# A change to a kernel

A Trainium2 kernel in raw Bass. Each change is traced through the code before it is run; then its result is given, and at the end why.

## The inputs

From the reference program:

~~~python
D_MODEL = 1024
BATCH = 1
SEQ = 256
DEPTH = 2
MEM_LEN = 256
BRANCH_WIDTH = D_MODEL // 2
N_BRANCH = 4
RWKV_HEAD_DIM = 64
RWKV_HEADS = BRANCH_WIDTH // RWKV_HEAD_DIM
RWKV_LORA = 64
RWKV_GN_EPS = 64e-5
MLA_NOPE = 64
MLA_ROPE = 32
MLA_V = 64
MLA_HEADS = BRANCH_WIDTH // MLA_V
MLA_Q_LORA = 3 * D_MODEL // 8
MLA_KV_LORA = D_MODEL // 4
ROPE_THETA = 10000.0
Q_BLOCK = 128
CONV_KERNEL = 31
XATTN_HEADS = 4
XATTN_HEAD_DIM = BRANCH_WIDTH // XATTN_HEADS
DEEPNORM_ALPHA = (2.0 * DEPTH) ** 0.25
DEEPNORM_BETA = (8.0 * DEPTH) ** -0.25
LN_EPS = 1e-5
RMS_EPS = 1e-6
MASK_VALUE = -1e30
RWKV_SHIFT_COLS = 3 * BRANCH_WIDTH + 2 * RWKV_LORA
SPLIT_SIZES = (
    RWKV_SHIFT_COLS, BRANCH_WIDTH,
    MLA_Q_LORA, MLA_KV_LORA, MLA_ROPE, BRANCH_WIDTH,
    2 * BRANCH_WIDTH, BRANCH_WIDTH,
    BRANCH_WIDTH, BRANCH_WIDTH,
    N_BRANCH * D_MODEL,
)
SPLIT_POINTS = tuple(int(s) for s in np.cumsum(SPLIT_SIZES)[:-1])
IN_COLS = int(sum(SPLIT_SIZES))
CTX_LEN = 256
def setup_inputs(seed=0):
    out = dict(first_inputs(seed))
    for name, value in second_inputs(seed + 1).items():
        if name != "x":
            out[name + "_2"] = value
    return out
def setup_inputs(seed=0):
    import zlib
    import numpy as np
    out = dict(_drawn_inputs(seed))
    spreads = {}
    factors = {'mem': 6.805,
     'b_gate': 8.0,
     'rwkv_w2': 8.0,
     'rwkv_a0': 8.0,
     'rwkv_a2': 2.935,
     'rwkv_k_k': 8.0,
     'rwkv_k_a': 8.0,
     'rwkv_lnx_g': 8.0,
     'rwkv_lnx_b': 8.0,
     'mla_q_norm': 8.0,
     'mla_w_uq': 4.362,
     'mla_kv_norm': 8.0,
     'mla_w_ukv': 3.08,
     'conv_b': 8.0,
     'conv_ln_g': 8.0,
     'conv_ln_b': 8.0,
     'xattn_w_mem_kv': 6.552,
     'b_mod_2': 2.957,
     'g_pre_2': 8.0,
     'g_post_2': 8.0,
     'na_rpb_2': 8.0,
     'swa_sink_2': 8.0}
    for name, (base, spread) in spreads.items():
        noise = np.random.default_rng([zlib.crc32(name.encode()), seed]).standard_normal(out[name].shape)
        drawn = base * np.exp(spread * noise) if base else spread * noise
        out[name] = __import__('jax').numpy.asarray(drawn.astype(out[name].dtype))
    for name, factor in factors.items():
        out[name] = (out[name] * factor).astype(out[name].dtype)
    return out
~~~

## The kernel

This version passes the check below. Parts that the changes do not touch are left out, as marked.

~~~python
import math
from contextlib import ExitStack
import numpy as np
import concourse.bass as bass
from concourse import mybir
F32 = mybir.dt.float32
F32R = mybir.dt.float32r
I32 = mybir.dt.int32
ALU = mybir.AluOpType
ACT = mybir.ActivationFunctionType
AX = mybir.AxisListType
P = 128
D = 1024
KD = D // P
T = 256
NT = T // P
DEPTH = 2
W = 512
KW = W // P
# ... lines 20 to 29 left out
def feeds(*names):
    for name in names:
        PANEL[name] = len(PANEL)
def turn(bank, *names):
    for name in names:
        USE[name] = (bank, TURNS[bank])
        TURNS[bank] += 1
def stream_of_a_layer():
    def rows(w):
        feeds(*[("mod", 4 * w + n) for n in range(4)])
        for b in range(2):
# ... lines 41 to 98 stand in the diff
DECAY = math.exp(-0.5)
U_CV, U_CG, U_QL, U_KVL, U_PE, U_XQ = 0, 4, 8, 11, 13, 14
U_R, U_K, U_V, U_L = 18, 22, 26, 30
U_GR, U_GM, U_GC, U_GX = 32, 36, 40, 44
N_UNITS = 48
# ... lines 104 to 157 left out
def first_model(nc, io, x_tok, mod, out=None):
    with ExitStack() as ctx:
# ... lines 160 to 163 left out
        hT = sb("hT", [P, N_UNITS, T])
# ... lines 165 to 170 left out
        brT = sb("brT", [P, 4 * KW, T])
# ... lines 172 to 177 left out
        ext = sb("ext", [P, 15, T])
# ... lines 179 to 183 left out
        bank = ctx.enter_context(nc.psum_tensor("m1_bank", [P, 8, 512], F32))
# ... lines 185 to 190 left out
        def v(name, i=0, rows=slice(0, P)):
            return vec[rows, VEC1[name] + i:VEC1[name] + i + 1]
        def A(i):
            return bank[:, 2 + i, :]
        ident = c("ident")
        eps6, eps5, eps_gn, eps_ln = (small[:, n:n + 1] for n in range(180, 184))
        ln_rows = hT[:, 20:28, :].rearrange("p u t -> p (u t)")
        mrow = ext[:, 10:14, :].rearrange("p k t -> p (k t)")
# ... lines 199 to 202 left out
        lat_sq, lat_n = ext[:, 0:5, :], ext[:, 5:10, :]
        lat_std, lat_var, lat_tmp = hT[:, 4:6, :], hT[:, 6:8, :], ext[:, 0:2, :]
# ... lines 205 to 208 left out
        conv_sq = hT[:, U_CV:U_CV + 4, :]
        pm, sw, sa = units(0, 13), units(13, 4), units(17, 4)
        cum, Pi, Pn, Pp = units(21, 4), units(25, 4), units(29, 4), units(33, 4)
        kk, k2, rsq = units(37, 4), units(41, 4), units(45, 4)
        AR = wk(49, 16).rearrange("p (g i s t) -> p g i s t", g=4, i=2, s=4)
        Bf, Kf = units(65, 4), units(69, 4)
        Btm = hT[:, 14:18, :].rearrange("p u t -> p (u t)").rearrange("p (i c) -> p i c", c=W)
        Ktm = hT[:, 18:22, :].rearrange("p u t -> p (u t)").rearrange("p (i c) -> p i c", c=W)
        Vtm = hT[:, 22:26, :].rearrange("p u t -> p (u t)").rearrange("p (i c) -> p i c", c=W)
        bv = hT[:, 26:30, :]
        S = hT[:, 30:32, :].rearrange("p n (g v) -> p n g v", g=4)
        X = hT[:, 36:44, :].rearrange("p u t -> p (u t)").rearrange("p (i h s c) -> p i h s c", i=NT, h=HEADS, s=2)
# ... lines 221 to 225 left out
        UX = wk(32, 4).rearrange("p (s h c) -> p s h c", s=2, h=HEADS)
        UA, UV = wk(32, 2), wk(34, 2)
        MT = wk(36, 4).rearrange("p (c g k) -> p c g k", c=2, g=4)
        Y = hT[:, 44:48, :].rearrange("p u t -> p (u t)").rearrange("p (i c) -> p i c", c=W)
# ... lines 230 to 236 stand in the diff
            "xT_ps xT_sb xT_split high_in split_in branches_read mem_in conv_h conv_pad conv_sg conv_acc mean_ps cen_in csq_in var_ps "
            "cstd_in cnorm conv_act conv_done lat_sq_in lat_ps lat_std lat_n_in q_ps k_ps v_ps q_sb rope_in v_sb kpe_in "
            "sc_ps sm_in exp_in p_in pt_ps pt_sb o_ps o_done ang_in trig_in mixed tanh_in wa_ps wa_in "
            "kk_in ksq_in knorm_ps knorm_in rwkv_f tm_ps tm_in rk_in bonus_ps prod_ps prod_in pow_ps0 pow_ps1 pow_dve0 pow_dve1 pow_act0 pow_act1 "
# ... lines 241 to 276 left out
        def _(pe):
# ... lines 278 to 280 left out
            with pe.Fori(0, DEPTH) as l:
# ... lines 282 to 289 left out
                def mod_rows(w):
                    for v in range(2 * w, 2 * w + 2):
                        for half in range(2):
                            wt = panel(("mod", 2 * v + half)).rearrange("p (k c) -> p k c", c=512)
                            if half == 0:
                                out = free(("row", v))
                            for k in range(4):
                                last = mm(out[32 * k:32 * k + 32, :], cact[:, 4 * half + k, :], wt[:, k, :],
                                          start=(half == 0), stop=(half == 1))
                            last.then_inc(s["panel_used"], 1)
                def mod_columns(w):
                    for v in range(2 * w, 2 * w + 2):
                        b, k = USE[("row", v)]
                        pe.wait_ge(bank_free[b], l * TURNS[b] + k + 2)
                    out = free(("col", w))
                    for u in range(8):
                        last = mm(out[:, 2 * u:2 * u + 2], mrow[:, u * P:(u + 1) * P], c("sum4", 2), start=True, stop=True)
                    last.then_inc(s["mcol_ps"], 1)
                def gate(q, p):
                    w = panel(("gate", q, p)).rearrange("p (u k c) -> p u k c", u=2, k=KD)
                    out = free(("gate", q, p))
                    for u in range(2):
                        for k in range(KD):
                            last = mm(out[:, u * T:(u + 1) * T], w[:, u, k, :], xF[:, k, :], start=(k == 0), stop=(k == KD - 1))
                    last.then_inc(s["panel_used"], 1)
                def branch(q):
                    w = panel(("branch", q)).rearrange("p (u k c) -> p u k c", u=4, k=KW)
                    for u in range(4):
                        if u % 2 == 0:
                            out = free(("branch", q, u // 2))
                        for k in range(KW):
                            last = mm(out[:, (u % 2) * T:(u % 2 + 1) * T], w[:, u, k, :], brT[:, (q // 2) * 4 + k, :],
                                      start=(k == 0), stop=(k == KW - 1))
                    last.then_inc(s["panel_used"], 1)
# ... lines 324 to 364 left out
                for n in range(24):
# ... lines 366 to 376 left out
                            last = mm(A(0)[:, 0:T], c("ones"), conv[:, k, :], start=(k == 0), stop=(k == KW - 1))
                        last.then_inc(s["mean_ps"], 1)
                    if n == 21:
                        pe.wait_ge(s["csq_in"], l + 1)
# ... lines 381 to 391 stand in the diff
                        for b in range(24)]
                w_uk = w29[:, 1024:2048].rearrange("p (k h c) -> p k h c", k=2, h=HEADS)
                for h in range(HEADS):
                    if h == 2:
# ... lines 396 to 401 left out
                    elif h == 6:
                        last.then_inc(s["panel_used"], 1)
                for h in range(HEADS):
                    if h == 4:
                        pe.wait_ge(s["q_sb"], 2 * l + 1)
                        pe.wait_ge(s["rope_in"], 2 * l + 1)
                    out = A((5, 0, 1, 2)[h // 2])[0:64, (h % 2) * T:(h % 2 + 1) * T]
                    for k in range(2):
# ... lines 410 to 416 stand in the diff
                panel(("lat", 3))
                for i in range(NT):
                    for k in range(2):
                        last = mm(A(3 + i), lat_n[:, 3 + k, i * P:(i + 1) * P], w[:, k * W:(k + 1) * W],
# ... lines 421 to 424 left out
                for a in range(4):
# ... lines 426 to 431 left out
                    for h in range(nh):
                        out = A(h // 2)[:, (h % 2) * T:(h % 2 + 1) * T]
                        if a < 2:
                            last = mm(out, qf[0:96, h, i * P:(i + 1) * P], kf[0:96, h, :], start=True, stop=True)
                        else:
# ... lines 437 to 459 stand in the diff
                    for h in range(nh):
                        for kt in range(2):
                            if a < 2:
                                last = mm(A(4)[(h % 2) * 64:(h % 2 + 1) * 64, (h // 2) * P:(h // 2 + 1) * P],
                                          vm[:, kt, h * 64:(h + 1) * 64], probT[:, 2 * h + kt, :],
                                          start=(kt == 0), stop=(kt == 1))
                            else:
# ... lines 467 to 476 stand in the diff
                    rows = slice(half * 64, half * 64 + 64)
                    for k in range(KW):
# ... lines 479 to 501 stand in the diff
                        pe.wait_ge(s["tm_in"], 4 * l + 1)
                    for i in range(NT):
                        for k in range(KW):
                            last = transpose(A((2 * n) % 4 + i)[:, k * P:(k + 1) * P], src[:, k, i * P:(i + 1) * P])
# ... lines 506 to 508 left out
                for k in range(KW):
                    last = mm(A(4 + k // 2)[:, (k % 2) * T:(k % 2 + 1) * T], c("head_ones"), rsq[:, k, :],
# ... lines 511 to 526 left out
                for i in range(NT):
# ... lines 528 to 531 left out
                    for g in range(4):
# ... lines 533 to 535 left out
                        rhs = AR[:, g, i, :, :].rearrange("p s t -> p (s t)")
                        mm(A(b), Bf[:, g, i * P:(i + 1) * P], rhs, start=True, stop=True)
                        mm(A(b + 1), Kf[:, g, i * P:(i + 1) * P], rhs, start=True, stop=True)
                        for par in range(2):
# ... lines 540 to 549 stand in the diff
                        heads4(q, ND, NTD, 3 * q + 1).then_inc(pow_ps[q], 1)
                    for h in range(HEADS):
                        last = mm(A(5)[:, h * 64:(h + 1) * 64], MKT[:, h, :], Vtm[:, i, h * 64:(h + 1) * 64],
                                  start=True, stop=True)
# ... lines 554 to 581 left out
                    for q in range(2):
                        pe.wait_ge(pow_dve[q], k * dve_n[q] + 8)
                        for h in range(4 * q, 4 * q + 4):
                            last = mm(A(3 * q)[:, (h % 4) * P:(h % 4 + 1) * P], U[:, h, :],
# ... lines 586 to 594 stand in the diff
                    for g in range(4):
                        for ch in chunks:
                            rows = slice(64 * ch, 64 * ch + 64)
                            last = mm(A(1 + ch)[:, g * P:(g + 1) * P], UA[rows, g * P:(g + 1) * P],
                                      Btm[rows, i, g * P:(g + 1) * P], start=True, stop=True)
# ... lines 600 to 605 left out
                    for ch in chunks:
                        rows = slice(64 * ch, 64 * ch + 64)
                        for h in range(HEADS):
                            at = slice(h * 64, (h + 1) * 64)
                            out_ = A(4 + ch)[64 * (h % 2):64 * (h % 2) + 64, (h // 2) * 64:(h // 2 + 1) * 64]
                            mm(out_, Btm[rows, i, at], UV[rows, at], start=h < 2, stop=False, skip_group_check=True)
                            mm(out_, Ktm[rows, i, at], Vtm[rows, i, at], start=False, stop=False, skip_group_check=True)
                    for h in range(HEADS):
# ... lines 614 to 620 stand in the diff
                        rows = slice(64 * ch, 64 * ch + 64)
                        pe.wait_ge(s["st_in"], 4 * l + n1 + 1)
                        if n1 < 3:
                            for g in range(4):
# ... lines 625 to 627 left out
                               start=False, stop=True, skip_group_check=True).then_inc(s["st_ps"], 1)
                        if ch == 0:
                            pe.wait_ge(s["zt_in"], k + 1)
                        for h in range(HEADS):
# ... lines 632 to 639 stand in the diff
                        last = transpose(A(4 + k // 2)[:, (k % 2) * T + i * P:(k % 2) * T + (i + 1) * P],
                                         Y[:, i, k * P:(k + 1) * P])
                last.then_inc(s["yt_ps"], 1)
                gate(1, 1)
                pe.wait_ge(s["rw_done"], l + 1)
                branch(0)
                branch(1)
# ... lines 647 to 657 left out
        def _(act):
# ... lines 659 to 665 left out
            a_(cact[:, :, 0:2], cin[:, :, :], ACT.Silu).then_inc(s["c_act"], 1)
            with act.Fori(0, DEPTH) as l:
                def used(name):
                    act.wait_ge(s["panel_used"], l * PANELS1 + PANEL[name] + 1)
                def mod_rows(w):
                    for v in range(2 * w, 2 * w + 2):
                        used(("mod", 2 * v + 1))
                        b = USE[("row", v)][0]
                        a_(mrow[:, (v % 2) * 512:(v % 2 + 1) * 512], bank[:, b, :], ACT.Copy).then_inc(bank_free[b], 1)
                def mod_columns(w):
                    act.wait_ge(s["mcol_ps"], l * PAIRS + w + 1)
                    b = USE[("col", w)][0]
                    a_(mod[:, bass.ds(l * 144 + 16 * w, 16)], bank[:, b, 0:16], ACT.Copy).then_inc(bank_free[b], 1)
                def gate(q, p):
                    t = MERGE_ORDER.index(q)
                    if p == 0 and t >= 2:
                        act.wait_ge(s["merged"], 8 * l + t - 1)
                    used(("gate", q, p))
                    for u in range(2):
                        at = q * 4 + p * 2 + u
                        last = a_(sgate(t)[:, 2 * p + u, :], bank[:, p, u * T:(u + 1) * T], ACT.Tanh,
                                  bias=half_b[:, at:at + 1], scale=0.5)
                    last.then_inc(bank_free[p], 1)
                    if p == 1:
                        act.drain()
                        act.sem_inc(s["sig_in"], 1)
# ... lines 692 to 713 left out
                for n in range(24):
# ... lines 715 to 717 left out
                    a_(hT[:, 2 * n:2 * n + 2, :], bank[:, n % 2, :].rearrange("p (u t) -> p u t", t=T),
                       ACT.Copy if n < 16 else ACT.Silu).then_inc(bank_free[n % 2], 1)
                    if 2 * n + 2 == U_CG + 4:
                        act.drain()
                        a_(hT[:, U_CG:U_CG + 4, :], hT[:, U_CG:U_CG + 4, :], ACT.Sigmoid).then_inc(s["conv_sg"], 1)
                    if n == 6:
                        act.drain()
                        a_(lat_sq, hT[:, U_QL:U_QL + 5, :], ACT.Square).then_inc(s["lat_sq_in"], 1)
# ... lines 726 to 730 left out
                        last.then_inc(s["lat_std"], 1)
                    if n == 20:
                        act.wait_ge(s["cen_in"], l + 1)
                        a_(conv_sq, conv, ACT.Square).then_inc(s["csq_in"], 1)
# ... lines 735 to 747 stand in the diff
                last.then_inc(s["conv_act"], 1)
                for n in range(2):
                    act.wait_ge(s["q_ps"], 2 * l + n + 1)
# ... lines 751 to 753 left out
                    last.then_inc(s["q_sb"], 1)
                for n in range(2):
                    act.wait_ge(s["k_ps"], 2 * l + n + 1)
# ... lines 757 to 763 stand in the diff
                last.then_inc(s["v_sb"], 1)
# ... lines 765 to 772 stand in the diff
                        last = a_(prob[:, h * T:(h + 1) * T], src, ACT.Exp, bias=small[:, h:h + 1], scale=sc,
                                  accum_out=small[:, 8 + h:9 + h])
                    last.then_inc(s["exp_in"], 1)
                    if a == 0:
# ... lines 777 to 797 stand in the diff
                for k in range(KW):
                    last = a_(sa[:, k, :], A(2 + k // 2)[:, (k % 2) * T:(k % 2 + 1) * T], ACT.Sigmoid, bias=v("a0", k))
# ... lines 800 to 818 stand in the diff
                        last = a_(dst[:, i, :], A((2 * n) % 4 + i), ACT.Copy)
                    last.then_inc(s["tm_in"], 1)
                act.wait_ge(s["tm_ps"], 4 * l + 4)
                for par in range(2):
                    last = a_(X[:, :, par::2, 0, :], A(2 + par).rearrange("p (i g c) -> p i g c", i=NT, g=4), ACT.Copy)
                last.then_inc(s["tm_in"], 1)
                def four(x):
                    return x.rearrange("p (h t) -> p h t", t=P)
# ... lines 827 to 836 stand in the diff
                        act.wait_ge(pow_ps[q], k * 9 + 2)
                        a_(mats(0, 2, 3)[:, :, hs[q], :], bank[:, 2 + 3 * q:4 + 3 * q, :].rearrange("p b (h t) -> p b h t", t=P),
                           ACT.Copy).then_inc(pow_act[q], 1)
                    for q in range(2):
# ... lines 841 to 863 stand in the diff
                              bias=v("lnx_b", k), scale=v("lnx_g", k))
                last.then_inc(s["yaff_in"], 1)
                gate(1, 1)
# ... lines 867 to 871 left out
        def _(dve):
# ... lines 873 to 906 left out
            with dve.Fori(0, DEPTH) as l:
# ... lines 908 to 913 left out
                def merge(q):
                    t = MERGE_ORDER.index(q)
                    u0 = 4 * (q % 2)
                    dve.wait_ge(s["sig_in"], 8 * l + t + 1)
                    dve.wait_ge(s["panel_used"], l * PANELS1 + PANEL[("branch", q)] + 1)
                    for j in range(2):
                        to = mg[:, u0 + 2 * j:u0 + 2 * j + 2, :] if t < 2 else sgate(t)[:, 2 * j:2 * j + 2, :]
                        V.scalar_tensor_tensor(to, sgate(t)[:, 2 * j:2 * j + 2, :], 1.0, bank[:, j, :].rearrange("p (u t) -> p u t", t=T),
                                               ALU.add, ALU.mult).then_inc(bank_free[j], 1)
                    dve.drain()
                    if t >= 2:
                        V.tensor_tensor(mg[:, u0:u0 + 4, :], mg[:, u0:u0 + 4, :], sgate(t), ALU.add)
                        dve.drain()
                    dve.sem_inc(s["merged"], 1)
# ... lines 928 to 931 left out
                V.tensor_tensor(padded[:, :, CONV_K - 1:], hT[:, U_CV:U_CV + 4, :], hT[:, U_CG:U_CG + 4, :], ALU.mult)\
# ... lines 933 to 953 left out
                V.reciprocal(lat_std, lat_std)
                refine(dve, V, lat_std, lat_var, lat_tmp)
                for j in range(5):
                    g = v("q_norm", j) if j < 3 else v("kv_norm", j - 3)
                    last = V.scalar_tensor_tensor(lat_n[:, j, :], hT[:, U_QL + j, :], g, lat_std[:, j // 3, :],
# ... lines 959 to 967 left out
                V.reciprocal(padded[:, 1, 0:T], padded[:, 0, 0:T])
# ... lines 969 to 972 left out
                V.tensor_tensor(kpe_tmp[lo, 0, :], hT[hi, U_PE, :], sinb[hi, :], ALU.mult)
                V.tensor_tensor(kpe_tmp[lo, 1, :], hT[lo, U_PE, :], cosb[lo, :], ALU.mult)
# ... lines 975 to 991 left out
                V.tensor_tensor(brT[:, 8:12, :], conv, hT[:, U_GC:U_GC + 4, :], ALU.mult).then_inc(s["conv_done"], 1)
                for a in range(4):
# ... lines 994 to 1008 left out
                        V.tensor_scalar(small[:, 0:4], small[:, 0:4], 128 ** -0.5, None, ALU.mult).then_inc(s["sm_in"], 1)
                    dve.wait_ge(s["exp_in"], 4 * l + a + 1)
                    V.reciprocal(small[:, 16:16 + nh], small[:, 8:8 + nh])
# ... lines 1012 to 1019 stand in the diff
                                    hT[:, gu:gu + 4, i * P:(i + 1) * P], ALU.mult).then_inc(s["o_done"], 1)
                n13 = M_L + 1
                V.tensor_tensor(pm[:, :, 1:T], hT[:, U_R:U_R + n13, 0:T - 1], hT[:, U_R:U_R + n13, 1:T], ALU.subtract)
                V.tensor_scalar(pm[:, :, 0:1], hT[:, U_R:U_R + n13, 0:1], -1.0, None, ALU.mult)
                dve.drain()
                for u in [M_L] + list(range(M_L)):
                    last = V.scalar_tensor_tensor(pm[:, u, :], pm[:, u, :], v("mu", u), hT[:, U_R + u, :], ALU.mult, ALU.add)
# ... lines 1027 to 1029 left out
                for k in range(KW):
                    last = V.tensor_scalar(kk[:, k, :], pm[:, M_K + k, :], v("k_k", k), None, ALU.mult)
                last.then_inc(s["kk_in"], 1)
                V.memset(AR[0:64, :, :, 1, :], 0.0)
# ... lines 1034 to 1061 stand in the diff
                dve.drain()
                for n in range(EXP_TERMS - 2, 0, -1):
# ... lines 1064 to 1069 stand in the diff
                dve.drain()
                V.tensor_tensor(Pp, cum, Pn, ALU.subtract)
                dve.drain()
                for k in range(KW):
                    V.tensor_tensor_scan(Pi[:, k, :], Pn[:, k, :], Pp[:, k, :], 0.0, ALU.mult, ALU.add)
                dve.drain()
                V.tensor_copy(Pp[:, :, 1:T], Pi[:, :, 0:T - 1])
                V.reciprocal(Pn, Pi)
# ... lines 1078 to 1080 left out
                V.tensor_tensor(Kf, k2, Pn, ALU.mult)
                V.tensor_tensor(Pn, sa, Pn, ALU.mult)
                dve.drain()
                V.tensor_tensor(Bf, kk, Pn, ALU.mult)
                for half in range(2):
                    rows = slice(64 * half, 64 * half + 64)
                    V.scalar_tensor_tensor(AR[rows, :, :, half, :].rearrange("p g i t -> p (g i) t"),
                                           kk[rows, :, :].rearrange("p g (i t) -> p (g i) t", t=P), -1.0,
                                           Pp[rows, :, :].rearrange("p g (i t) -> p (g i) t", t=P), ALU.mult, ALU.mult)
                    V.tensor_tensor(AR[rows, :, :, 2 + half, :].rearrange("p g i t -> p (g i) t"),
                                    pm[rows, M_R:M_R + 4, :].rearrange("p g (i t) -> p (g i) t", t=P),
                                    Pi[rows, :, :].rearrange("p g (i t) -> p (g i) t", t=P), ALU.mult)
                Pend = small[:, 96:112].rearrange("p (g c) -> p g c", g=4)
                V.tensor_copy(Pend, Pi[:, :, :].rearrange("p g (c t) -> p g c t", t=CHUNK)[:, :, :, CHUNK - 1])
                V.memset(S[:, 0, :, :], 0.0)
                dve.drain()
                dve.sem_inc(s["rwkv_f"], 1)
                for k in range(KW):
# ... lines 1099 to 1105 stand in the diff
                                    pm[:, M_V + 2 * j:M_V + 2 * j + 2, :], ALU.mult)
                dve.drain()
                dve.wait_ge(s["tm_in"], 4 * l + 3)
                dve.sem_inc(s["st_in"], 1)
                def four(x):
                    return x.rearrange("p (h t) -> p h t", t=P)
                for i in range(NT):
# ... lines 1113 to 1140 left out
                        for q in range(2):
                            dve.wait_ge(pow_ps[q], k * 9 + 5 + 2 * level)
                            V.tensor_copy(G[:, hs[q], :], four(A(3 * q + 1))).then_inc(pow_dve[q], 1)
                        add_u(6 + 2 * level)
# ... lines 1145 to 1151 stand in the diff
                    last.then_inc(s["mt_in"], 1)
                    dve.wait_ge(s["zt_ps"], k + 1)
                    for par in range(2):
                        rows = slice(64 * par, 64 * par + 64)
                        last = V.tensor_tensor(AR[rows, :, i, 2 + par, :], four(A(0)[rows, :]), AR[rows, :, i, 2 + par, :], ALU.add)
# ... lines 1157 to 1163 left out
                dve.wait_ge(s["y_in"], 2 * l + 2)
                Y3 = Y[:, :, :].rearrange("p i (h c) -> p (i h) c", c=64)
                V.tensor_reduce(small[:, 32:48], Y3, AX.X, ALU.add)
                dve.drain()
# ... lines 1168 to 1174 stand in the diff
                V.tensor_scalar(small[:, 136:152], small[:, 32:48], 1.0 / 64, 64e-5, ALU.mult, ALU.add)
                V.reciprocal(small[:, 48:64], small[:, 48:64])
                refine(dve, V, small[:, 48:64], small[:, 136:152], small[:, 152:168])
                V.tensor_tensor(Y3, Y3, small[:, 48:64].unsqueeze(2).broadcast_to([P, 16, 64]), ALU.mult).then_inc(s["yn_in"], 1)
                dve.wait_ge(s["yaff_in"], l + 1)
                V.tensor_tensor(brT[:, 0:4, :], brT[:, 0:4, :], bv, ALU.add)
                dve.drain()
                V.tensor_tensor(brT[:, 0:4, :], brT[:, 0:4, :], hT[:, U_GR:U_GR + 4, :], ALU.mult)
                dve.drain()
                dve.sem_inc(s["rw_done"], 1)
                for q in (0, 1):
                    merge(q)
# ... lines 1187 to 1205 left out
                V.reciprocal(small[:, 70:72], small[:, 70:72])
# ... lines 1207 to 1233 left out
def layout_first(inp):
# ... lines 1235 to 1237 left out
    rows = np.zeros((DEPTH, 2 * D), np.float32)
    splits = np.cumsum([1664, 512, 384, 256, 32, 512, 1024, 512, 512, 512])
    for l in range(DEPTH):
        rw, rg, ql, kvl, pe, mg, cu, cg, xq, xg, merge = np.split(inp["w_in"][l], splits, axis=1)
# ... lines 1242 to 1256 left out
        for n, panel in enumerate(np.concatenate([uq, uk], axis=1).reshape(P, 2, PAN).transpose(1, 0, 2)):
            place(("lat", n), panel)
        place(("lat", 2), rows_panels(ukv[:, :, 64:].reshape(256, 512), 2)[0])
# ... lines 1260 to 1262 left out
        mp = panels_of_units(blocks(merge), 2)
        for n in range(4):
            op = panels_of_units(blocks(inp["w_o_branch"][l, n]), 4)
            for h in range(2):
# ... lines 1267 to 1269 left out
                place(("branch", q), op[h])
# ... lines 1271 to 1280 left out
        rows[l] = np.concatenate([inp["ln_g"][l], inp["ln_b"][l]])
    c = np.stack([inp["c_2"][0], inp["c_ctx_2"]], axis=1).reshape(KD, P, 2).transpose(1, 0, 2).reshape(P, 2 * KD)
    return {"c": np.ascontiguousarray(c), "panels1": panels, "vec1": vec, "lora": lora, "ln_rows": rows, "con": constants(),
# ... lines 1284 to 1335 left out
def second_model(nc, io, x_tok, mod, out):
    with ExitStack() as ctx:
# ... lines 1338 to 1348 left out
        rows = sb("rows", [P, 2, D])
# ... lines 1350 to 1360 left out
        bank = ctx.enter_context(nc.psum_tensor("m2_bank", [P, 8, 512], F32))
# ... lines 1362 to 1688 left out
        def _(act):
            a_ = nc.scalar.activation
            def norm_in(e, l, sub, tiles):
# ... lines 1692 to 1700 left out
                for st in range(2):
                    for hf in range(2):
                        last = a_(rows[:, st, hf * 512:(hf + 1) * 512], bank[:, 4 + 2 * st + hf, :], ACT.Copy)
# ... lines 1704 to 1815 left out
        def _(dve):
# ... lines 1817 to 1835 left out
            def norm_in(e, l, sub, tiles):
# ... lines 1837 to 1840 left out
                for j in range(tiles // 2):
# ... lines 1842 to 1844 left out
                    V.reciprocal(r, r)
# ... lines 1846 to 1855 left out
            def norm_out(e, tiles):
                for j in range(tiles // 2):
# ... lines 1858 to 1860 left out
                    V.reciprocal(r, r)
                    refine(dve, V, r, small[:, 48:50], small[:, 52:54])
                    for i in range(2 * j, 2 * j + 2):
                        halves = lambda x: x.rearrange("p (h c) -> p h c", h=2)
                        V.scalar_tensor_tensor(bank[:, 2 * i:2 * i + 2, :], bank[:, 2 * i:2 * i + 2, :], small[:, 12 + i:13 + i],
                                               halves(rows[:, i // 2, :]), ALU.mult, ALU.mult)
# ... lines 1867 to 1919 left out
            for l in range(DEPTH):
# ... lines 1921 to 1984 left out
                for n in range(item, item + count):
# ... lines 1986 to 1997 left out
                    V.reciprocal(small[:, m + 8:m + 10], small[:, m + 4:m + 6])
# ... lines 1999 to 2063 left out
~~~

## The check

Each version is built for the chip and then run in the instruction-level simulator with its race detector on. The run must end, and the outputs must be finite and agree with the reference within bounds. A version can fail by a data race, a semaphore race, a deadlock, NaN or inf, wrong values, a read of memory that it has not written, or a refusal by the build. The simulator fills memory that was never written with NaN and refuses most reads of bytes that still belong to an earlier tile. The race detector takes semaphore waits and drains, with what follows from them, as order. Queue order serves between TensorE's matmuls and transposes, except in the row-tile case below; on another engine it does not order a compute instruction's write after an earlier compute instruction's read, whatever the distance. It also counts as data races, when nothing orders them, two engines on one PSUM bank and 32-partition quadrant, reads included; two matmuls from different row tiles of one tiling mode into one bank and quadrant; and two Pool instructions in which different Q7 cores both read or both write the same 16 partitions, the cores being counted from each operand's start partition. A wait on an engine's compute instruction covers its earlier compute instructions. Most reads of SBUF or PSUM bytes last written under another tensor's name are refused, padding included.

## Change 1, to the kernel above

~~~diff
--- before.py
+++ after.py
@@ -41,58 +41,58 @@
             turn(b, ("row", 2 * w + b))
     def columns_of(w):
         turn(w % 2, ("col", w))
-    def gates(q):
-        feeds(("gate", q, 0), ("gate", q, 1), ("branch", q))
-        for p in range(2):
-            turn(p, ("gate", q, p))
-        for b in range(2):
-            turn(b, ("branch", q, b))
     feeds(*[("mem", n) for n in range(4)])
     for n in range(4):
         turn(n % 2, ("mem", n))
     for n in range(24):
         feeds(("in", n))
         turn(n % 2, ("in", n))
-    rows(0)
-    columns_of(0)
-    feeds(("lat", 0), ("lat", 1))
-    rows(1)
-    feeds(("lat", 2), ("lat", 3))
-    columns_of(1)
-    gates(4)
-    gates(5)
-    for w in (2, 3):
-        rows(w)
-        columns_of(w)
+    feeds(*[("lat", n) for n in range(4)])
+    def gate(q, p):
+        feeds(("gate", q, p))
+        turn(p, ("gate", q, p))
+    def branch(q):
+        feeds(("branch", q))
+        for b in range(2):
+            turn(b, ("branch", q, b))
+    for a in range(2):
+        gate(4 + a, 0)
+        rows(a)
+        gate(4 + a, 1)
+        columns_of(a)
+        branch(4 + a)
+    rows(2)
+    gate(2, 0)
+    columns_of(2)
+    gate(2, 1)
+    rows(3)
+    columns_of(3)
+    branch(2)
+    gate(3, 0)
+    gate(3, 1)
+    branch(3)
     rows(4)
-    turn(0, ("gate", 2, 0))
+    gate(6, 0)
     columns_of(4)
-    turn(1, ("gate", 2, 1))
-    for b in range(2):
-        turn(b, ("branch", 2, b))
-    feeds(("gate", 2, 0), ("gate", 2, 1), ("branch", 2))
+    gate(6, 1)
     rows(5)
-    feeds(("gate", 3, 0))
-    turn(0, ("gate", 3, 0))
+    gate(7, 0)
     columns_of(5)
+    branch(6)
+    gate(7, 1)
     rows(6)
-    feeds(("gate", 3, 1), ("branch", 3))
-    turn(1, ("gate", 3, 1))
+    branch(7)
+    gate(0, 0)
     columns_of(6)
-    for b in range(2):
-        turn(b, ("branch", 3, b))
-    for w in (7, 8):
-        rows(w)
-        columns_of(w)
-    gates(6)
-    for q in (7, 0):
-        for p in range(2):
-            feeds(("gate", q, p))
-            turn(p, ("gate", q, p))
-    feeds(("branch", 7), ("gate", 1, 0), ("gate", 1, 1), ("branch", 0), ("branch", 1))
-    for name in (("branch", 7), ("gate", 1), ("branch", 0), ("branch", 1)):
-        for b in range(2):
-            turn(b, name + (b,))
+    rows(7)
+    columns_of(7)
+    gate(0, 1)
+    rows(8)
+    gate(1, 0)
+    columns_of(8)
+    gate(1, 1)
+    branch(0)
+    branch(1)
     feeds(*[("out", n) for n in range(4)])
 stream_of_a_layer()
 ALPHA = (2.0 * DEPTH) ** 0.25
@@ -230,7 +230,7 @@
         Ysq = hT[:, 40:44, :].rearrange("p u t -> p (u t)")
         mg = hT[:, 0:8, :]
         def sgate(t):
-            return hT[:, 8:12, :] if t % 2 == 0 else brT[:, 0:4, :] if t < 4 else hT[:, 36:40, :]
+            return hT[:, 8:12, :] if t % 2 == 0 else ext[:, 0:4, :]
         yln = hT[:, 12:20, :].rearrange("p u t -> p (u t)").rearrange("p (i c) -> p i c", c=D)
         s = {n: ctx.enter_context(nc.semaphore("m1_" + n)) for n in (
             "slot0 slot1 slot2 slot3 loaded c_in c_act mcol_ps vec_in half_in rows_in x_in out_st panel_used bank_free0 bank_free1 "
@@ -381,11 +381,8 @@
                         for k in range(KW):
                             last = mm(A(1)[:, 0:T], c("ones"), conv_sq[:, k, :], start=(k == 0), stop=(k == KW - 1))
                         last.then_inc(s["var_ps"], 1)
-                pe.wait_ge(s["c_act"], 1)
-                mod_rows(0)
                 pe.wait_ge(s["lat_n_in"], l + 1)
                 transpose_x(2)
-                mod_columns(0)
                 pe.wait_ge(s["cnorm"], l + 1)
                 w28, w29 = panel(("lat", 0)), panel(("lat", 1))
                 w_uq = [w28[:, b * P:(b + 1) * P] if b < 16 else w29[:, (b - 16) * P:(b - 15) * P]
@@ -410,7 +407,6 @@
                         last = mm(out, w_uk[:, k, h, :], lat_n[:, 3 + k, :], start=(k == 0), stop=(k == 1))
                     if h % 4 == 3:
                         last.then_inc(s["k_ps"], 1)
-                mod_rows(1)
                 w = panel(("lat", 2))
                 pe.wait_ge(s["q_sb"], 2 * l + 2)
                 pe.wait_ge(s["rope_in"], 2 * l + 2)
@@ -437,23 +433,27 @@
                             last = mm(out, hT[:, U_XQ + h, i * P:(i + 1) * P], kmT[:, h, :], start=True, stop=True)
                     last.then_inc(s["sc_ps"], 1)
                     if a == 0:
-                        mod_columns(1)
+                        pe.wait_ge(s["c_act"], 1)
                     if a < 2:
                         gate(4 + a, 0)
+                    mod_rows(a)
+                    if a < 2:
                         gate(4 + a, 1)
-                    else:
-                        mod_rows(a)
+                    elif a == 2:
+                        gate(2, 0)
                     pe.wait_ge(s["p_in"], 4 * l + a + 1)
                     for h in range(nh):
                         for kt in range(2):
                             last = transpose(A(h // 2)[:, ((h % 2) * 2 + kt) * P:((h % 2) * 2 + kt + 1) * P],
                                              prob[:, h * T + kt * P:h * T + (kt + 1) * P])
                     last.then_inc(s["pt_ps"], 1)
-                    if a < 2:
-                        pe.wait_ge(s["conv_done"], l + 1)
-                        branch(4 + a)
+                    mod_columns(a)
+                    if a == 2:
+                        gate(2, 1)
                     else:
-                        mod_columns(a)
+                        if a == 0:
+                            pe.wait_ge(s["conv_done"], l + 1)
+                        branch(2 if a == 3 else 4 + a)
                     pe.wait_ge(s["pt_sb"], 4 * l + a + 1)
                     if a:
                         pe.wait_ge(s["o_done"], 4 * l + a)
@@ -467,10 +467,7 @@
                                 last = mm(A(4)[:, h * P:(h + 1) * P], vmem[:, kt, h * P:(h + 1) * P],
                                           probT[:, 2 * h + kt, :], start=(kt == 0), stop=(kt == 1))
                     last.then_inc(s["o_ps"], 1)
-                mod_rows(4)
-                gate(2, 0)
-                mod_columns(4)
-                gate(2, 1)
+                gate(3, 0)
                 pe.wait_ge(s["tanh_in"], l + 1)
                 pe.wait_ge(s["vec_in"], 32 * (l + 1))
                 for half, rhs in ((0, rsq[0:64, 0, :]), (1, pm[64:128, M_L, :])):
@@ -479,23 +476,22 @@
                         last = mm(A(2 * half + k // 2)[:, (k % 2) * T:(k % 2 + 1) * T],
                                   lora[rows, k * P:(k + 1) * P], rhs, start=True, stop=True)
                 last.then_inc(s["wa_ps"], 1)
+                gate(3, 1)
                 pe.wait_ge(s["o_done"], 4 * l + 4)
-                branch(2)
                 pe.wait_ge(s["ksq_in"], l + 1)
                 for k in range(KW):
                     last = mm(A(4 + k // 2)[:, (k % 2) * T:(k % 2 + 1) * T], c("head_ones"), rsq[:, k, :],
                               start=True, stop=True)
                 last.then_inc(s["knorm_ps"], 1)
+                branch(3)
+                mod_rows(4)
+                gate(6, 0)
+                mod_columns(4)
+                gate(6, 1)
                 mod_rows(5)
-                gate(3, 0)
+                gate(7, 0)
                 mod_columns(5)
-                mod_rows(6)
-                gate(3, 1)
-                mod_columns(6)
-                branch(3)
-                for w in (7, 8):
-                    mod_rows(w)
-                    mod_columns(w)
+                branch(6)
                 pe.wait_ge(s["rwkv_f"], l + 1)
                 for n, src in enumerate((Bf, Kf, pm[:, M_V:M_V + 4, :])):
                     if n == 2:
@@ -540,10 +536,14 @@
                             last = mm(A(b + 2)[:, par * P:(par + 1) * P], AR[:, g, i, par, :],
                                       Bf[:, g, i * P:(i + 1) * P], start=True, stop=True)
                         last.then_inc(s["prod_ps"], 1)
-                        if g == 1:
-                            gate(6 + i, i)
+                        if g == 1 and i == 0:
+                            gate(7, 1)
+                        elif g == 1:
+                            mod_rows(7)
                         elif g == 3 and i == 0:
-                            gate(6, 1)
+                            mod_rows(6)
+                        elif g == 3:
+                            mod_columns(7)
                     pe.wait_ge(s["prod_in"], k * 4 + 4)
                     for q in range(2):
                         heads4(q, NTD, ND, 3 * q)
@@ -586,9 +586,9 @@
                                       X[:, i, h, :, :].rearrange("p s c -> p (s c)"), start=True, stop=True)
                         last.then_inc(pow_ps[q], 1)
                     if i == 0:
-                        branch(6)
+                        branch(7)
                     else:
-                        gate(0, 0)
+                        gate(0, 1)
                     pe.wait_ge(pow_act[0], k * act_n[0] + 6)
                     pe.wait_ge(pow_dve[1], k * dve_n[1] + 9)
                     chunks = range(2 if i == 0 else 1)
@@ -614,7 +614,8 @@
                         at = slice(h * 64, (h + 1) * 64)
                         mm(A(3)[:, at], QkT[:, h, :], Vtm[:, i, at], start=h == 0, stop=False, skip_group_check=True)
                         mm(A(3)[:, at], QbT[:, h, :], UV[:, at], start=False, stop=False, skip_group_check=True)
-                    gate(7 * (1 - i), i)
+                    if i == 0:
+                        gate(0, 0)
                     pe.wait_ge(s["mt_in"], k + 1)
                     for ch in range(2):
                         n1 = 2 * i + ch
@@ -632,8 +633,11 @@
                             last = mm(A(3)[rows, h * 64:(h + 1) * 64], AR[:, h // 2, i, 2 + h % 2, rows], S[:, n1 % 2, h // 2, :],
                                       start=False, stop=True, skip_group_check=True)
                     last.then_inc(s["y_ps"], 1)
-                branch(7)
+                    if i == 0:
+                        mod_columns(6)
+                mod_rows(8)
                 gate(1, 0)
+                mod_columns(8)
                 pe.wait_ge(s["yn_in"], l + 1)
                 for i in range(NT):
                     for k in range(KW):
@@ -735,13 +739,11 @@
                     if n == 22:
                         act.wait_ge(s["var_ps"], l + 1)
                         a_(padded[:, 0, 0:T], A(1)[:, 0:T], ACT.Sqrt, bias=eps5[:, :], scale=1.0 / W).then_inc(s["cstd_in"], 1)
-                mod_rows(0)
                 for n in range(4):
                     act.wait_ge(s["xT_ps"], 8 * l + 4 + n + 1)
                     i, q = n // 2, n % 2
                     a_(xF[:, 4 * q:4 * q + 4, i * P:(i + 1) * P],
                        A(2 + n).rearrange("p (k t) -> p k t", t=P), ACT.Copy).then_inc(s["xT_sb"], 1)
-                mod_columns(0)
                 act.wait_ge(s["cnorm"], l + 1)
                 for k in range(KW):
                     last = a_(conv[:, k, :], conv[:, k, :], ACT.Silu, bias=v("conv_ln_b", k), scale=v("conv_ln_g", k))
@@ -757,7 +759,6 @@
                     for j in range(2):
                         a_(kf[0:64, 4 * n + 2 * j:4 * n + 2 * j + 2, :],
                            A(((5, 0), (1, 2))[n][j])[0:64, :].rearrange("p (h t) -> p h t", t=T), ACT.Copy)
-                mod_rows(1)
                 used(("lat", 3))
                 for i in range(NT):
                     last = a_(vm[:, i, :], A(3 + i), ACT.Copy)
@@ -765,8 +766,6 @@
                 for a in range(4):
                     nh = 8 if a < 2 else 4
                     sc = 1.0 if a < 2 else 128 ** -0.5
-                    if a == 0:
-                        mod_columns(1)
                     act.wait_ge(s["sm_in"], 4 * l + a + 1)
                     for h in range(nh):
                         src = prob[:, h * T:(h + 1) * T] if a < 2 else A(h // 2)[:, (h % 2) * T:(h % 2 + 1) * T]
@@ -777,21 +776,21 @@
                         act.wait_ge(s["half_in"], l + 1)
                     if a < 2:
                         gate(4 + a, 0)
+                    mod_rows(a)
+                    if a < 2:
                         gate(4 + a, 1)
-                    else:
-                        mod_rows(a)
+                    elif a == 2:
+                        gate(2, 0)
                     act.wait_ge(s["pt_ps"], 4 * l + a + 1)
                     for b in range(nh // 2):
                         last = a_(probT[:, 4 * b:4 * b + 4, :], A(b).rearrange("p (b q) -> p b q", q=P), ACT.Copy)
                     last.then_inc(s["pt_sb"], 1)
-                    if a >= 2:
-                        mod_columns(a)
-                mod_rows(4)
-                gate(2, 0)
-                mod_columns(4)
-                gate(2, 1)
+                    mod_columns(a)
+                    if a == 2:
+                        gate(2, 1)
                 act.wait_ge(s["mixed"], l + 1)
                 a_(rsq[0:64, 0, :], pm[0:64, M_L, :], ACT.Tanh).then_inc(s["tanh_in"], 1)
+                gate(3, 0)
                 act.wait_ge(s["wa_ps"], l + 1)
                 for k in range(KW):
                     a_(sw[:, k, :], A(k // 2)[:, (k % 2) * T:(k % 2 + 1) * T], ACT.Sigmoid, bias=v("w0", k))
@@ -800,19 +799,18 @@
                 last.then_inc(s["wa_in"], 1)
                 act.wait_ge(s["kk_in"], l + 1)
                 a_(rsq, kk, ACT.Square).then_inc(s["ksq_in"], 1)
+                gate(3, 1)
                 act.wait_ge(s["knorm_ps"], l + 1)
                 for j in range(2):
                     last = a_(rsq[:, 2 * j:2 * j + 2, :], A(4 + j).rearrange("p (u t) -> p u t", t=T), ACT.Sqrt)
                 last.then_inc(s["knorm_in"], 1)
+                mod_rows(4)
+                gate(6, 0)
+                mod_columns(4)
+                gate(6, 1)
                 mod_rows(5)
-                gate(3, 0)
+                gate(7, 0)
                 mod_columns(5)
-                mod_rows(6)
-                gate(3, 1)
-                mod_columns(6)
-                for w in (7, 8):
-                    mod_rows(w)
-                    mod_columns(w)
                 for n, dst in enumerate((Btm, Ktm, Vtm)):
                     act.wait_ge(s["tm_ps"], 4 * l + n + 1)
                     for i in range(NT):
@@ -827,10 +825,13 @@
                 for i in range(NT):
                     k = 2 * l + i
                     hs = [slice(4 * q, 4 * q + 4) for q in range(2)]
+                    if i == 0:
+                        gate(7, 1)
+                    else:
+                        mod_rows(7)
                     for q in range(2):
                         act.wait_ge(pow_ps[q], k * 9 + 1)
                         a_(NT2[:, hs[q], :], four(A(3 * q + 1)), ACT.Copy).then_inc(pow_act[q], 1)
-                    gate(6 + i, i)
                     act.wait_ge(s["rv_ps"], k + 1)
                     a_(X[:, i, :, 1, :], A(5).rearrange("p (h c) -> p h c", c=64), ACT.Copy).then_inc(s["rv_in"], 1)
                     for q in range(2):
@@ -841,23 +842,27 @@
                         act.wait_ge(pow_ps[q], k * 9 + 3)
                         a_(N2[:, hs[q], :], four(A(3 * q)), ACT.Copy).then_inc(pow_act[q], 1)
                     if i == 0:
-                        gate(6, 1)
+                        mod_rows(6)
+                    else:
+                        mod_columns(7)
                     for level in range(2):
                         for q in range(2):
                             act.wait_ge(pow_ps[q], k * 9 + 5 + 2 * level)
                             a_(Tr[:, hs[q], :], four(A(3 * q)), ACT.Copy).then_inc(pow_act[q], 1)
                     act.wait_ge(pow_ps[0], k * 9 + 9)
                     a_(UX[:, :, 0:4, :], A(0).rearrange("p (h s c) -> p s h c", h=4, s=2), ACT.Copy).then_inc(pow_act[0], 1)
-                    if i:
-                        gate(0, 0)
-                    gate(7 * (1 - i), i)
+                    gate(0, i)
                     act.wait_ge(s["y_ps"], k + 1)
                     a_(Y[:, i, :], A(3), ACT.Copy).then_inc(s["y_in"], 1)
+                    if i == 0:
+                        mod_columns(6)
                 act.wait_ge(s["ystd_req"], 2 * l + 1)
                 a_(Ysq, Y[:, :, :].rearrange("p i c -> p (i c)"), ACT.Square).then_inc(s["ysq_in"], 1)
+                mod_rows(8)
                 act.wait_ge(s["ystd_req"], 2 * l + 2)
                 a_(small[:, 48:64], small[:, 32:48], ACT.Sqrt, bias=eps_gn[:, :], scale=1.0 / 64).then_inc(s["ystd_in"], 1)
                 gate(1, 0)
+                mod_columns(8)
                 act.wait_ge(s["yt_ps"], l + 1)
                 for k in range(KW):
                     last = a_(brT[:, k, :], A(4 + k // 2)[:, (k % 2) * T:(k % 2 + 1) * T], ACT.Identity,
@@ -1012,8 +1017,8 @@
                     dve.drain()
                     V.tensor_tensor(p3, p3, small[:, 16:16 + nh].unsqueeze(2).broadcast_to([P, nh, T]),
                                     ALU.mult).then_inc(s["p_in"], 1)
-                    if a < 2:
-                        merge(4 + a)
+                    if a != 2:
+                        merge(2 if a == 3 else 4 + a)
                     dve.wait_ge(s["o_ps"], 4 * l + a + 1)
                     b0, gu = (4, U_GM) if a < 2 else (12, U_GX)
                     V.tensor_tensor(brT[:, b0:b0 + 4, i * P:(i + 1) * P], A(4).rearrange("p (c q) -> p c q", q=P),
@@ -1034,28 +1039,11 @@
                 V.memset(AR[0:64, :, :, 3, :], 0.0)
                 V.memset(AR[64:128, :, :, 0, :], 0.0)
                 V.memset(AR[64:128, :, :, 2, :], 0.0)
-                merge(2)
                 dve.wait_ge(s["wa_in"], l + 1)
                 for k in range(KW):
                     V.tensor_scalar(k2[:, k, :], sa[:, k, :], 1.0, v("k_a", k), ALU.subtract, ALU.mult)
                 dve.drain()
                 V.scalar_tensor_tensor(k2, k2, 1.0, pm[:, M_K:M_K + 4, :], ALU.add, ALU.mult)
-                dve.wait_ge(s["knorm_in"], l + 1)
-                V.tensor_scalar(Pn, rsq, 1e-20, None, ALU.max)
-                dve.drain()
-                V.reciprocal(Pn, Pn)
-                dve.drain()
-                for j in range(2):
-                    V.tensor_tensor(Pn[:, 2 * j:2 * j + 2, :], A(4 + j).rearrange("p (u t) -> p u t", t=T),
-                                    Pn[:, 2 * j:2 * j + 2, :], ALU.mult)
-                dve.drain()
-                V.tensor_tensor(rsq, rsq, Pn, ALU.add)
-                dve.drain()
-                V.tensor_scalar(rsq, rsq, 0.5, 1e-12, ALU.mult, ALU.max)
-                dve.drain()
-                V.reciprocal(rsq, rsq)
-                dve.drain()
-                V.tensor_tensor(kk, kk, rsq, ALU.mult)
                 V.tensor_scalar(Pp, sw, 0.5, None, ALU.subtract)
                 dve.drain()
                 V.scalar_tensor_tensor(cum, Pp, EXP_COEF[-1], Pp, ALU.add, ALU.mult)
@@ -1064,6 +1052,24 @@
                     V.scalar_tensor_tensor(cum, cum, EXP_COEF[n], Pp, ALU.add, ALU.mult)
                     dve.drain()
                 V.tensor_scalar(cum, cum, EXP_COEF[0], EXP_TOP, ALU.add, ALU.mult)
+                dve.drain()
+                merge(3)
+                dve.wait_ge(s["knorm_in"], l + 1)
+                V.tensor_scalar(Pn, rsq, 1e-20, None, ALU.max)
+                dve.drain()
+                V.reciprocal(Pn, Pn)
+                dve.drain()
+                for j in range(2):
+                    V.tensor_tensor(Pn[:, 2 * j:2 * j + 2, :], A(4 + j).rearrange("p (u t) -> p u t", t=T),
+                                    Pn[:, 2 * j:2 * j + 2, :], ALU.mult)
+                dve.drain()
+                V.tensor_tensor(rsq, rsq, Pn, ALU.add)
+                dve.drain()
+                V.tensor_scalar(rsq, rsq, 0.5, 1e-12, ALU.mult, ALU.max)
+                dve.drain()
+                V.reciprocal(rsq, rsq)
+                dve.drain()
+                V.tensor_tensor(kk, kk, rsq, ALU.mult)
                 dve.drain()
                 V.tensor_tensor(Pn.rearrange("p g (c t) -> p (g c) t", t=CHUNK), cum.rearrange("p g (c t) -> p (g c) t", t=CHUNK),
                                 over_heads(c("scan", CHUNK), 16), ALU.mult)
@@ -1099,7 +1105,7 @@
                     V.scalar_tensor_tensor(rsq[:, k, :], pm[:, M_R + k, :], v("r_k", k), k2[:, k, :], ALU.mult, ALU.mult)
                 dve.drain()
                 dve.sem_inc(s["rk_in"], 1)
-                merge(3)
+                merge(6)
                 dve.wait_ge(s["bonus_ps"], l + 1)
                 for j in range(2):
                     V.tensor_tensor(bv[:, 2 * j:2 * j + 2, :], A(4 + j).rearrange("p (u t) -> p u t", t=T),
@@ -1145,7 +1151,7 @@
                     dve.wait_ge(pow_ps[1], k * 9 + 9)
                     V.tensor_copy(UX[:, :, 4:8, :], A(3).rearrange("p (h s c) -> p s h c", h=4, s=2)).then_inc(pow_dve[1], 1)
                     if i == 0:
-                        merge(6)
+                        merge(7)
                     dve.wait_ge(s["mt_ps"], k + 1)
                     for ch in range(2 if i == 0 else 1):
                         last = V.tensor_tensor(MT[:, ch, :, :], four(A(1 + ch)), over_heads(c("head_ones"), 4), ALU.mult)
@@ -1168,7 +1174,6 @@
                 V.tensor_scalar(small[:, 32:48], small[:, 32:48], 1.0 / 64, None, ALU.mult)
                 dve.drain()
                 V.tensor_tensor(Y3, Y3, small[:, 32:48].unsqueeze(2).broadcast_to([P, 16, 64]), ALU.subtract).then_inc(s["ystd_req"], 1)
-                merge(7)
                 dve.wait_ge(s["ysq_in"], l + 1)
                 V.tensor_reduce(small[:, 32:48], Ysq.rearrange("p (h c) -> p h c", c=64), AX.X, ALU.add).then_inc(s["ystd_req"], 1)
                 dve.wait_ge(s["ystd_in"], l + 1)
~~~

### Trace

1. Hunks in order.
 - Stream: `feeds`/`turn` reordered; indices in `PANEL` and `USE` for banks 0 and 1 change.
 - `sgate`: odd `t` moves from `brT[:, 0:4, :]` or `hT[:, 36:40, :]` to `ext[:, 0:4, :]`.
 - PE: `mod_rows`, `mod_columns`, `gate`, `branch` move; the `c_act` wait moves into `a == 0`; the `conv_done` wait stays at `a == 0` only.
 - ACT: the same moves on the consuming side.
 - DVE: merges 2, 3, 6, 7 move earlier; the `EXP_COEF` block goes before the `knorm_in` block.

2. Does PE consume panels in feed order?
 - Feed after the `lat` panels: g40, r0, g41, c0, b4, g50, r1, g51, c1, b5, r2, g20, c2, g21, r3, c3, b2, g30, g31, b3, r4, g60, c4, g61, r5, g70, c5, b6, g71, r6, b7, g00, c6, r7, c7, g01, r8, g10, c8, g11, b0, b1.
 - PE, a=0: g40, r0, g41, c0, b4. a=1: the same with q=5. a=2: r2, g20, c2, g21. a=3: r3, c3, b2.
 - Then g30, g31 (after `wa_ps`), b3 (after `knorm_ps`), r4, g60, c4, g61, r5, g70, c5, b6.
 - Products, i=0: g71 at g=1, r6 at g=3, b7, g00, c6. i=1: r7, c7, g01. Then r8, g10, c8, g11, b0, b1. The two sequences are equal.

3. Are the bank turns equal too? A row uses bank `b`, a column `w % 2`, a gate `p`, a branch both.
 - Bank 0 late: row10, g70, b6, row12, b7, g00, c6, row14, row16, g10, c8.
 - Bank 1 late: row11, c5, b6, g71, row13, b7, row15, c7, g01, row17, g11. PE issues both lists in this order.
 - Panels and turns per layer keep their number, since only the order changed.
 - The slot-loading lines are left out; `lat` 0 becomes index 28 where it was 32.

4. Can ACT block PE in attention?
 - a=0: ACT does exp, the `half_in` wait, g40, r0, g41, then waits `pt_ps`. PE issues those three before its `p_in` wait, and DVE's `p_in` needs only `exp_in`, already incremented.
 - ACT does c0 after `pt_sb`; PE issues c0 after `pt_ps`. `branch(4)` needs bank 0 from c0 and bank 1 from g41, both supplied.
 - a=2: ACT's `gate(2, 0)` has t=2 and waits `merged >= 8*l + 1`, met by `merge(4)` at a=0.
 - a=3: `merge(2)` needs `sig_in >= 8*l + 3` from g21 at a=2, and b2, which PE issues after c3. No cycle.

5. Does `branch(2)` read finished `brT[:, 4:8, :]`? DVE writes it at a=0 and a=1 with `o_done` increments. At a=2 PE passes `pe.wait_ge(s["o_done"], 4 * l + a)`, value 4l+2, before a=3. For `branch(6)` and `branch(7)`, `brT[:, 12:16, :]` is covered by `pe.wait_ge(s["o_done"], 4 * l + 4)`.

6. The stretch between attention and RWKV.
 - g30 on PE precedes the `tanh_in` wait, and bank 0 comes from `merge(2)`, which DVE runs before its a=3 `o_ps` wait. ACT does tanh, then g30, then waits `wa_ps`.
 - g31 on ACT follows the `ksq_in` increment; on PE it precedes the `ksq_in` wait.
 - `merge(3)` follows `wa_in` and waits for b3. PE reaches b3 after the knorm matmuls, whose condition is `ksq_in`, from DVE's earlier `kk_in`. ACT's `knorm_in` needs only `knorm_ps`.
 - PE's r4 waits for `merge(3)` to free the banks. ACT's g60 needs merged 3, g70 merged 4: merges 2 and 3, both available.
 - b6 fills banks 0 and 1; DVE frees them in `merge(6)` after `rk_in`, which needs no later PE work.

7. The RWKV loop.
 - i=0: PE's g71 needs bank 1 from `merge(6)`; `sig_in` 5 came from g61. ACT waits for g71 before its first `pow_ps`; PE needs only `tm_in`, given earlier, as far as the printed lines show.
 - r6 fills the banks; ACT empties them after `pow_ps` 3, before b7. `merge(7)` needs `sig_in` 6 (g71) and b7, which PE issues right after its last `pow_ps` increments.
 - g00 on bank 0 waits for `merge(7)`, which stands before DVE's `mt_ps` wait, so the later `mt_in` is reachable. ACT's g00 (t=6) needs merged 5.
 - c6 follows `y_ps`; ACT copies Y, then c6.
 - i=1: r7 and c7 on PE at g=1 and g=3; ACT takes r7 first and c7 after N2. g01 then finds bank 1 free.
 - Tail: r8 needs g01 and row14 freed; ACT takes r8 after `Ysq`. g10 (t=7) needs merged 6, `merge(7)`. c8 precedes the `yn_in` wait, and ACT's `ystd_in` comes before g10. No cycle.

8. Is `mrow` overwritten while PE reads it? Rows w+1 come after columns w on ACT, and `act.wait_ge(s["mcol_ps"], l * PAIRS + w + 1)` closes that for 6→7 and 7→8. PE reads `mrow` only after `bank_free` of both rows, and later gates on the bank only raise that count. `cact` is covered by the moved `c_act` wait, ahead of `mod_rows(0)`.

9. Is `ext[:, 0:4, :]` free for odd `t`?
 - Printed tenants: `lat_sq` (0:5) and `lat_tmp` (0:2); `lat_n` takes 5:10 and `mrow` 10:14. The two tenants finish before `lat_n_in`, so before ACT's a=1 `sm_in`.
 - Among the gates, t=3, 5, 7 alternate behind `merged >= 8*l + t - 1`. In the next layer `lat_sq` at n=6 follows input that descends from `merge(1)`.
 - Views in lines 199-208 and 221-225 are left out; whether one lies in `ext` cannot be read.
 - The old `hT[:, 36:40, :]` is `X` for i=0, so gate 7 during i=0 would have struck it; the new place avoids that.

10. Waits lost with the removed blocks.
 - Gates read `xF`, which ACT copies before the q work; PE's `q_sb` wait at 2l+2 covers those earlier copies.
 - Removed rows 0 and columns 0 waited on ACT copies before the `xF` copies, so the q banks lose nothing.
 - Scores preceded the old columns 1, so they lose no wait there.
 - With `merge(2)` gone before `wa_in`, writes to `k2`, `Pp` and `cum` still follow the a=3 `o_ps` and `wa_in`.
 - With `merge(7)` gone after `ystd_req`, the write to `small[:, 32:48]` follows `ysq_in`, which ACT gives only after that increment.

11. The moved DVE polynomial. `Pp` is units 33:37, `cum` 21:25, `Pn` 29:33: disjoint. `cum` ends with a drain; knorm then uses `Pn` and `rsq`; `kk` ends with a drain before `Pn` is refilled from `cum`. The Trainium skill, on VectorE, says that program order alone does not make read-after-write safe; each dependent pair here has its drain. `A(4)`/`A(5)` stay untouched by PE until `rwkv_f`, and DVE reads them after ACT via `knorm_in`.

12. PSUM in banks 0 and 1: every handover from ACT or DVE back to PE passes `bank_free`, and every one from PE passes `panel_used` or `mcol_ps`, which meets the Trainium skill's PSUM rule of guarding by bank. Rows and gates contract over all 128 partitions, so no second row tile enters.

13. Weighing. Orders agree, no cycle forms and the dependences traced are closed. The riskiest new access is ACT's odd gate into `ext[:, 0:4, :]`, closed by `act.wait_ge(s["merged"], 8 * l + t - 1)` and, for the latent tenants, by `sm_in`. Unseen aliases in `ext` remain the doubt, a possible data race. The forecast is a pass.

Verdict before the run: it passes the check (chance of passing: 77 in 100).

### Result

The version passed the check. It also gave the right result on a Trainium2 chip.

## Why change 1 passed

A near version deadlocked:

~~~text
DeadlockException: Deadlock detected!
simulate(): machine quiescent with 26 timeline(s) still parked — deadlock:
  Core 0: PE waits for ACT, ACT waits for PE.
  The program has branches, so an instruction said to be still to come may never run.
  Core 0: PE is stuck at I-2583 (Matmult, kernel.py:297): m1_bank_free1 (Sem115) is 34 an
~~~

From that version to this one:

~~~diff
--- before.py
+++ after.py
@@ -826,11 +826,11 @@
                     k = 2 * l + i
                     hs = [slice(4 * q, 4 * q + 4) for q in range(2)]
-                    for q in range(2):
-                        act.wait_ge(pow_ps[q], k * 9 + 1)
-                        a_(NT2[:, hs[q], :], four(A(3 * q + 1)), ACT.Copy).then_inc(pow_act[q], 1)
                     if i == 0:
                         gate(7, 1)
                     else:
                         mod_rows(7)
+                    for q in range(2):
+                        act.wait_ge(pow_ps[q], k * 9 + 1)
+                        a_(NT2[:, hs[q], :], four(A(3 * q + 1)), ACT.Copy).then_inc(pow_act[q], 1)
                     act.wait_ge(s["rv_ps"], k + 1)
                     a_(X[:, i, :, 1, :], A(5).rearrange("p (h c) -> p h c", c=64), ACT.Copy).then_inc(s["rv_in"], 1)
~~~

The tight place is the product loop at `i == 0`. PE issues `gate(7, 1)` after `g == 1` and `mod_rows(6)` after `g == 3`, both before `heads4(q, ND, NTD, 3 * q + 1).then_inc(pow_ps[q], 1)`. Row 13 of `mod_rows(6)` uses bank 1, whose turn just before it is `gate(7, 1)`. So PE cannot reach that increment until ACT has emptied the gate.

ACT now calls `gate(7, 1)` before `act.wait_ge(pow_ps[q], k * 9 + 1)`. In the near version that wait stood first: ACT waited for PE's first `pow_ps` increment, PE for ACT's release of bank 1. The message says this: PE stuck at a `Matmult` on `m1_bank_free1` at 34, "PE waits for ACT, ACT waits for PE". Counting the new stream from 0, `gate(7, 1)` is bank 1's turn 33 and row 13 its turn 34. With the offset that `k + 2` in `mod_columns` suggests, 34 means turn 33 is not yet released. The message is cut off before the value waited for, but by the line numbers `kernel.py:297` is the `mm` in `mod_rows`, which with that count makes it row 13.

The kernel before the change had ACT's gates after that wait safely: PE's two gates at `i == 0` there took banks 0 and 1, one each.

The rule comes from the code's counts; the message confirms the cycle.

The trace in hindsight. The forecast was right. Step 7 decided it: "ACT waits for g71 before its first `pow_ps`" is the order that matters, though the step does not say that row 13 needs the bank g71 holds, nor what the other order would do. Step 3's bank 1 list "g71, row13" has the missing half. Step 13 named the odd gate into `ext` as the riskiest access; the near run points to ACT's order instead.

Steps 3, 7 and 9 rested partly on left-out lines (slot loading, product waits, other views in `ext`). The pass settles those for the simulator's run, and the chip gave the right result.

To carry over. When work that shares PSUM banks is interleaved into a producer's loop, check for each reuse of a bank that the consumer releases the earlier turn before it waits on anything the producer issues after the reuse.
